# A change to a kernel

A Trainium2 kernel in Tile. Each change is traced through the code before it is run; then its result is given, and at the end why.

## The inputs

From the reference program:

~~~python
D_MODEL = 1024
BATCH = 1
SEQ = 256
DEPTH = 2
SSM_WIDTH = D_MODEL // 4
SSM_GROUP = 16
SSM_GROUPS = SSM_WIDTH // SSM_GROUP
SSM_STATE = 64
HEAD_DIM = 64
DSA_HEADS = (3 * D_MODEL // 8) // HEAD_DIM
DSA_WIDTH = DSA_HEADS * HEAD_DIM
DSA_LATENT = 2 * HEAD_DIM
IDX_HEADS = 4
IDX_DIM = 64
TOPK_MAX = 256
FOX_HEADS = (3 * D_MODEL // 8) // HEAD_DIM
FOX_WIDTH = FOX_HEADS * HEAD_DIM
REL_BUCKETS = 32
REL_MAX_EXACT = 16
REL_MAX_DIST = 128
FFN_HIDDEN = 2816
BLOCK_Q = 128
EPS = 1e-6
NEG = -1e30
IN_SPLITS = (SSM_WIDTH, DSA_WIDTH, DSA_LATENT, IDX_HEADS * IDX_DIM, IDX_DIM, IDX_HEADS,
             FOX_WIDTH, FOX_WIDTH, FOX_WIDTH, FOX_HEADS, D_MODEL, D_MODEL, D_MODEL)
IN_WIDTH = sum(IN_SPLITS)
kernel_name = 'hybrid_s5_dsa_fox_gated_block'
~~~

The reference program's inputs, by name, type and shape:

~~~text
x: float32 [1, 256, 1024]
ffn1_norm: float32 [2, 1024]
ffn1_w_gate: float32 [2, 1024, 2816]
ffn1_w_up: float32 [2, 1024, 2816]
ffn1_w_down: float32 [2, 2816, 1024]
mix_norm: float32 [2, 1024]
w_in: float32 [2, 1024, 5322]
ssm_lambda_re: float32 [2, 16, 64]
ssm_lambda_im: float32 [2, 16, 64]
ssm_log_dt: float32 [2, 16]
ssm_b_re: float32 [2, 16, 64, 16]
ssm_b_im: float32 [2, 16, 64, 16]
ssm_c_re: float32 [2, 16, 16, 64]
ssm_c_im: float32 [2, 16, 16, 64]
ssm_d: float32 [2, 256]
ssm_w_glu: float32 [2, 256, 512]
dsa_kv_norm: float32 [2, 128]
dsa_w_uk: float32 [2, 128, 64]
dsa_w_uv: float32 [2, 128, 64]
rel_bias: float32 [32, 6]
fox_b_f: float32 [2, 6]
w_branch_ssm: float32 [2, 256, 1024]
w_branch_dsa: float32 [2, 384, 1024]
w_branch_fox: float32 [2, 384, 1024]
w_out: float32 [2, 1024, 1024]
ffn2_norm: float32 [2, 1024]
ffn2_w_gate: float32 [2, 1024, 2816]
ffn2_w_up: float32 [2, 1024, 2816]
ffn2_w_down: float32 [2, 2816, 1024]
final_norm: float32 [1024]
~~~

## The kernel

This version passes the check below. Parts that the changes do not touch are left out, as marked.

~~~python
import math
from contextlib import ExitStack
import numpy as np
import concourse.bass as bass
import concourse.tile as tile
from concourse import mybir
F32 = mybir.dt.float32
F32R = mybir.dt.float32r
I32 = mybir.dt.int32
AF = mybir.ActivationFunctionType
OP = mybir.AluOpType
AX = mybir.AxisListType
PSUM = bass.MemoryType.PSUM
DRAM = bass.MemoryType.DRAM
P = 128
T = 256
D = 1024
KT = D // P
F = 2816
FK = F // P
L = 2
H = 6
HD = 64
TOPK = 64
NEG = -1e30
EPS = 1e-6
MAGIC = 12582912.0
U0, QB0, X0, QC0, V0, G0 = 0, 256, 640, 1092, 1860, 2250
CKV, QI, KI, WI, XW = 0, 128, 384, 448, 452
FC, VW = 384, 390
C_FFN1, C_MIX, C_FFN2, C_KV, C_D, C_LRE, C_LIM, C_DT, C_N = 0, 16, 32, 48, 50, 54, 70, 86, 102
ORDER = [("gate", "dsa", 0), ("gate", "dsa", 1), ("gate", "fox", 0), ("gate", "fox", 1), ("gate", "ssm", 0),
         ("branch", "dsa", 0), ("branch", "fox", 0), ("gate", "ssm", 1),
         ("glu", "ssm", 0), ("branch", "dsa", 1), ("branch", "ssm", 0), ("branch", "fox", 1), ("branch", "ssm", 1)]
GATE = {"ssm": 0, "dsa": 1, "fox": 2}
BRANCH_K = {"ssm": 2, "dsa": 3, "fox": 3}
RAW_BUFS = 4
HI_AHEAD = 4
LO_AHEAD = 3
HI_FORCE = 2
LO_FORCE = 1
LATENCY = 0.2
SAME = 0.13
TICK = 1.5
FEED = 0.3
BACKLOG = 1.5
PREP = 0.0
EAGER = 0.0
PACE = 20.0
ST_BUFS = 3
SPILL = 1.0, 1.5
def f_chunks():
    return [(c, min(512, F - c)) for c in range(0, F, 512)]
def plan(a):
    units = []
    def add(w, k0, nk, c0, n):
        k = k0
        while k < k0 + nk:
            m = min(2 if len(units) > 1 else 1, k0 + nk - k)
            units.append((w[k * P:(k + m) * P, c0:c0 + n].rearrange("(k p) c -> p k c", p=P), m, n))
            k += m
    def ffn(l, which):
        wg, wu, wd = (a[f"{which}_w_{n}"][l] for n in ("gate", "up", "down"))
        for i, (c0, n) in enumerate(f_chunks()):
            order = [(wg, 0), (wu, 0), (wg, 4), (wu, 4)] if i == 0 else [(wg, 0), (wg, 4), (wu, 0), (wu, 4)]
            for w, k0 in order:
                add(w, k0, 4, c0, n)
        for d in range(2):
            for k0 in range(0, FK, 4):
                add(wd, k0, min(4, FK - k0), d * 512, 512)
    def mix(l):
        w = a["w_in"][l]
# ... lines 73 to 94 left out
class Clock:
    def __init__(self):
        self.t = dict.fromkeys(("pe", "dve", "act", "pool", "dma"), 0.0)
        self.done = {}
    def ready(self, ap, eng=None):
        t, by = self.done.get(ap.tensor.name, (0.0, eng))
        return t + (SAME if by == eng else LATENCY)
    def put(self, eng, cost, outs, ins):
        start = max([self.t[eng]] + [self.ready(x, eng) for x in ins])
        self.t[eng] = start + cost
        for x in outs:
            self.done[x.tensor.name] = start + cost + (1.8 if eng == "dma" else 0), eng
    def after(self, eng, t):
        self.t[eng] = max(self.t[eng], t)
    def late(self, eng, cost, out, src):
        self.t[eng] += 1.0
        self.done[out.tensor.name] = max(self.t[eng], self.ready(src)) + cost + 1.8, "dma"
    @staticmethod
    def cost(eng, op, out, aps, kw):
# ... lines 114 to 116 left out
        if eng == "pe":
            if op == "transpose":
                return 0.107
            return (4 if aps[1].dtype == F32 else 1) * max(n / 2380, out.shape[0] / 1200)
        scalars = sum(x.shape[1:] == (1,) or list(x.shape[1:]) == [1] for x in aps[2:])
        if eng == "act":
            return 0.05 + n / 1200 + 0.045 * scalars + (0.13 if "accum_out" in kw else 0)
# ... lines 124 to 132 left out
    def __init__(self, eng, name, clock):
        self.eng, self.name, self.clock = eng, name, clock
# ... lines 135 to 154 left out
    def __init__(self, nc, clock):
        self.tensor = Engine(nc.tensor, "pe", clock)
        self.vector = Engine(nc.vector, "dve", clock)
        self.scalar = Engine(nc.scalar, "act", clock)
        self.gpsimd = Engine(nc.gpsimd, "pool", clock)
        self.sync = Engine(nc.sync, "sp", clock)
BANK = "bank"
class Trunk:
    def __init__(self, ctx, tc, a, out):
# ... lines 164 to 167 left out
        pool = lambda **kw: ctx.enter_context(tc.tile_pool(**kw))
# ... lines 169 to 178 left out
        self.bg, self.wait, self.rank, self.due, self.backlog = [], {}, {}, {}, {}
        self.spill = False
        self.units = plan(a)
        self.raw, self.split_tiles, self.freed = {}, {}, {}
        self.n_dma = self.n_hi = self.n_lo = self.n_used = 0
    def bank_free(self):
        return self.tcount - 3 not in self.tlive
    def talloc(self):
        i = self.tcount
        assert self.bank_free(), "a scratch bank is still held"
        self.tcount += 1
        t = self.tp.tile([P, 512], F32, tag="t", name="ps_t")
        self.tlive[i] = t
        return i, t
    def bank(self):
        yield BANK
        return self.talloc()
    def tfree(self, i):
        del self.tlive[i]
    def spawn(self, gen, rank=0, backlog=BACKLOG):
        self.rank[gen] = rank
        self.wait[gen] = None
        self.due[gen], self.backlog[gen] = math.inf, backlog
        self.bg.append(gen)
        return gen
    def urgency(self, g):
        return self.rank[g] if self.clock.t["pe"] < self.due[g] else 0
    def step(self, g):
        self.now = g
        try:
            self.wait[g] = next(g)
        except StopIteration:
            self.bg.remove(g)
    def blocked(self, g):
        w = self.wait[g]
        if w is BANK:
            return not self.bank_free()
        return not w() if callable(w) else w in self.bg
    def when(self, g):
        w = self.wait[g]
        return self.clock.ready(w) if isinstance(w, bass.AP) else 0.0
    def feed(self):
        now, ready = self.clock.t["pe"] + FEED, self.clock.ready
        while self.n_hi < min(self.n_used + HI_AHEAD, self.n_dma) and ready(self.raw[self.n_hi]) <= now:
            self.feed_hi(self.n_hi + 1)
        while self.n_lo < min(self.n_used + LO_AHEAD, self.n_hi) and ready(self.split_tiles[self.n_lo]) <= now:
            self.feed_lo(self.n_lo + 1)
    def tick(self):
        t = self.clock.t
        now = t["pe"]
        while t["pe"] < now + TICK:
            self.feed()
            for g in sorted(self.bg, key=self.urgency):
                if not self.blocked(g) and self.when(g) <= t["pe"] + EAGER and max(t["dve"], t["act"]) <= now + self.backlog[g]:
                    self.step(g)
                    break
            else:
                return
    def finish(self, *gens):
        while any(g in self.bg for g in gens):
            left = [g for g in gens if g in self.bg and not self.blocked(g)]
            left += [g for g in self.bg if g not in gens and not self.blocked(g)]
            assert left, "no generator can go on"
            self.step(min(left, key=lambda g: (g not in gens, self.when(g))))
    def feed_dma(self, upto):
        while self.n_dma < min(upto, len(self.units)):
            ap, nk, n = self.units[self.n_dma]
            t = self.rawp.tile([P, 2, 512], F32, tag="raw", name="raw")
            self.clock.after("dma", self.freed.get(self.n_dma - RAW_BUFS, 0.0))
            self.nc.sync.dma_start(t[:, :nk, :n], ap)
            self.raw[self.n_dma] = t
            self.n_dma += 1
    def feed_hi(self, upto):
        while self.n_hi < min(upto, len(self.units)):
            i = self.n_hi
            _, nk, n = self.units[i]
            self.feed_dma(i + 1)
            hi = self.piecep.tile([P, 2, 512], F32R, tag="hi", name="hi", bufs=HI_AHEAD + 1)
            self.nc.scalar.activation(hi[:, :nk, :n], self.raw[i][:, :nk, :n], AF.Copy)
            self.split_tiles[i] = hi
            self.n_hi += 1
    def feed_lo(self, upto):
        nc = self.nc
        while self.n_lo < min(upto, len(self.units)):
# ... lines 263 to 266 left out
            lo = self.piecep.tile([P, 2, 512], F32R, tag="lo", name="lo", bufs=LO_AHEAD + 1)
# ... lines 268 to 288 left out
    def acc(self, n=2):
        return [self.accp.tile([P, 512], F32, tag="acc", name="ps_acc") for _ in range(n)]
    def mm_tok(self, ps, xs, k0, nk, n, first, last):
        mm = self.nc.tensor.matmul
        for k, hi, lo in self.weights(nk, n):
            k += k0
            xh, xl = xs(k)
            for t in range(2):
                c = slice(t * P, t * P + P)
                mm(ps[t][:, :n], xh[:, c], hi, start=k == first, stop=False)
                mm(ps[t][:, :n], xh[:, c], lo, start=False, stop=False)
                mm(ps[t][:, :n], xl[:, c], hi, start=False, stop=k == last)
                if t == 0:
                    self.tick()
    def mm_col(self, ps, xs, k0, nk, n, first, last):
        mm = self.nc.tensor.matmul
        for k, hi, lo in self.weights(nk, n):
            k += k0
            xh, xl = xs(k)
            for i in range(n // P):
                c = slice(i * P, i * P + P)
                o = ps[i // 2][:, (i % 2) * T:(i % 2) * T + T]
                mm(o, hi[:, c], xh, start=k == first and i % 2 == 0, stop=False, skip_group_check=True)
                mm(o, hi[:, c], xl, start=False, stop=False, skip_group_check=True)
                mm(o, lo[:, c], xh, start=False, stop=k == last, skip_group_check=True)
                if i == 1:
                    self.tick()
    def hx(self, k):
        hi, lo = self.hT[k // 4]
        return hi[:, k % 4], lo[:, k % 4]
    def ts(self, o, i, s1, s2=None, op0=OP.mult, op1=None, eng=None):
        eng = eng or self.nc.vector
        if op1 is None:
            eng.tensor_scalar(o, i, s1, None, op0=op0)
        else:
            eng.tensor_scalar(o, i, s1, s2, op0=op0, op1=op1)
    def scale_rows(self, o, i, s):
        if self.clock.t["act"] < self.clock.t["dve"]:
            self.nc.scalar.activation(o, i, AF.Copy, scale=s)
        else:
            self.ts(o, i, s)
    def copy(self, o, i):
        if self.clock.t["act"] < self.clock.t["dve"]:
            self.nc.scalar.activation(o, i, AF.Copy)
        else:
            self.nc.vector.tensor_copy(o, i)
    def rsqrt(self, y, v, between=None):
        w = v.shape[1]
        m = self.small.tile([P, 2], F32, tag="rsqm", name="rsqm")[:, :w]
        t = self.small.tile([P, 2], F32, tag="rsqt", name="rsqt")[:, :w]
        self.ts(y.bitcast(I32), v.bitcast(I32), -0.5, 1597463007.0, OP.mult, OP.add)
        self.ts(m, v, -0.5)
        c = [slice(i, i + 1) for i in range(w)]
        for n in range(3):
            if n == 2 and between:
                between()
            for i in c:
                self.ts(t[:, i], y[:, i], y[:, i], m[:, i], OP.mult, OP.mult)
            for i in c:
                self.ts(y[:, i], t[:, i], 1.5, y[:, i], OP.add, OP.mult)
    def poly(self, q, z, coefs):
        self.ts(q, z, coefs[0])
        for i, c in enumerate(coefs[1:]):
            self.nc.vector.scalar_tensor_tensor(q, q, float(c), z, op0=OP.add, op1=OP.mult)
            if i % 3 == 2:
                yield
    def exp(self, o, x, tmp):
        nf, r, q = tmp
        stt = self.nc.vector.scalar_tensor_tensor
        self.ts(r, x, -87.0, 88.0, OP.max, OP.min)
        self.ts(nf, r, 1.4426950408889634, MAGIC, OP.mult, OP.add)
        self.ts(nf, nf, MAGIC, None, OP.subtract)
        yield
        stt(r, nf, -0.693359375, r, op0=OP.mult, op1=OP.add)
        stt(r, nf, 2.12194440e-4, r, op0=OP.mult, op1=OP.add)
        yield from self.poly(q, r, [1 / 40320, 1 / 5040, 1 / 720, 1 / 120, 1 / 24, 1 / 6, 0.5, 1.0])
        self.ts(nf.bitcast(I32), nf, 127.0, 8388608.0, OP.add, OP.mult)
        stt(o, q, 1.0, nf, op0=OP.add, op1=OP.mult)
        yield
    def sincos(self, s, c, x, tmp):
        nf, r, z, q = tmp
        stt, tt = self.nc.vector.scalar_tensor_tensor, self.nc.vector.tensor_tensor
        self.ts(nf, x, 1 / math.pi, MAGIC, OP.mult, OP.add)
        self.ts(nf, nf, MAGIC, None, OP.subtract)
        yield
        stt(r, nf, -3.140625, x, op0=OP.mult, op1=OP.add)
        stt(r, nf, -9.67025756835938e-4, r, op0=OP.mult, op1=OP.add)
        stt(r, nf, -6.277114152908325e-7, r, op0=OP.mult, op1=OP.add)
        yield
        self.ts(q, nf, 0.5, MAGIC, OP.mult, OP.add)
        self.ts(q, q, MAGIC, 2.0, OP.subtract, OP.mult)
        tt(nf, nf, q, op=OP.subtract)
        yield
        tt(nf, nf, nf, op=OP.mult)
        self.ts(nf, nf, -2.0, 1.0, OP.mult, OP.add)
        tt(z, r, r, op=OP.mult)
        yield
        f = math.factorial
        yield from self.poly(q, z, [1 / f(13), -1 / f(11), 1 / f(9), -1 / f(7), 1 / f(5), -1 / f(3)])
        stt(s, q, 1.0, r, op0=OP.add, op1=OP.mult)
        tt(s, s, nf, op=OP.mult)
        yield
        yield from self.poly(q, z, [-1 / f(14), 1 / f(12), -1 / f(10), 1 / f(8), -1 / f(6), 1 / f(4), -0.5])
        stt(c, q, 1.0, nf, op0=OP.add, op1=OP.mult)
        yield
    def squares(self, src, ch, ss, ts=(0, 1)):
        for t in ts:
            j = self.small.tile([P, 512], F32, tag="junk", name="junk", bufs=1)
            self.nc.scalar.activation(j, src[:, t, ch * 512:ch * 512 + 512], AF.Square, accum_out=ss[:, t, ch:ch + 1])
        if ch == 0:
            self.ts(ss[:, :, 0], ss[:, :, 0], 1.0 / D, EPS, OP.mult, OP.add)
    def rstd_of(self, ss):
        v = self.small.tile([P, 2], F32, tag="var", name="var")
        r = self.small.tile([P, 2], F32, tag="rstd", name="rstd")
        self.nc.vector.scalar_tensor_tensor(v, ss[:, :, 1], 1.0 / D, ss[:, :, 0], op0=OP.mult, op1=OP.add)
        self.rsqrt(r, v)
        return r
    def norm_T(self, src, gcol, hT):
# ... lines 407 to 409 left out
        for b in range(2):
            i, ps = yield from self.bank()
            for j in range(2):
                k = 2 * b + j
                for t in range(2):
                    nc.tensor.transpose(ps[:, j * T + t * P:j * T + t * P + P], src[:, t, k * P:k * P + P], self.ident)
            yield ps
            if gcol is None:
                h, lw = hi[:, 2 * b:2 * b + 2], lo[:, 2 * b:2 * b + 2]
                p3 = ps.rearrange("p (k t) -> p k t", k=2)
# ... lines 420 to 430 left out
    def new_hT(self, ch):
        return tuple(self.hpool.tile([P, 4, T], F32R, tag=f"h{ch}{n}", name=f"h{ch}{n}") for n in "hl")
    def chunk_done(self, ps, ch, scale, nxt):
# ... lines 434 to 440 left out
        self.squares(x, ch, self.ss)
        if nxt is None:
            for t in range(2):
                c = slice(ch * 512, ch * 512 + 512)
                nc.vector.tensor_tensor(self.y[:, t, c], x[:, t, c], self.fn[:, c], op=OP.mult)
            return None
        self.nexthT[ch] = self.new_hT(ch)
        return self.spawn(self.norm_T(x[:, :, ch * 512:ch * 512 + 512], nxt + 4 * ch, self.nexthT[ch]), -1)
    def last_chunk(self, ps, xs):
        nc, x, y = self.nc, self.x, self.y
        mm = nc.tensor.matmul
        tiles = list(self.weights(4, 512))
        for t in range(2):
            c = slice(t * P, t * P + P)
            for k, hi, lo in tiles:
                xh, xl = xs(FK - 4 + k)
                mm(ps[t], xh[:, c], hi, start=False, stop=False)
                mm(ps[t], xh[:, c], lo, start=False, stop=False)
                mm(ps[t], xl[:, c], hi, start=False, stop=k == 3)
        o = self.out.rearrange("b (t p) d -> p (b t) d", p=P)
        h = slice(512, D)
        c1, c2 = slice(0, 384), slice(384, D)
        def add(t):
            nc.vector.scalar_tensor_tensor(x[:, t, h], ps[t], 0.5, x[:, t, h], op0=OP.mult, op1=OP.add)
            self.squares(x, 1, self.ss, (t,))
        add(0)
        for t in range(2):
            nc.vector.tensor_tensor(y[:, t, h], x[:, t, h], self.fn[:, h], op=OP.mult)
            v = self.small.tile([P, 2], F32, tag="var", name="var")[:, :1]
            r = self.small.tile([P, 2], F32, tag="rstd", name="rstd")[:, :1]
            nc.vector.scalar_tensor_tensor(v, self.ss[:, t, 1:2], 1.0 / D, self.ss[:, t, 0:1], op0=OP.mult, op1=OP.add)
            self.rsqrt(r, v, (lambda: add(1)) if t == 0 else None)
            nc.scalar.activation(y[:, t, c1], y[:, t, c1], AF.Copy, scale=r)
            nc.scalar.dma_start(o[:, t, c1], y[:, t, c1])
            self.ts(y[:, t, c2], y[:, t, c2], r)
            nc.sync.dma_start(o[:, t, c2], y[:, t, c2])
    def new_ss(self):
        self.ss = self.small.tile([P, 2, 2], F32, tag="ss", name="ss")
        self.nexthT = [None, None]
    def ffn(self, nxt):
        nc, tc = self.nc, self.tc
# ... lines 482 to 484 left out
        with tc.tile_pool(name="ffn", bufs=1) as pool:
            ath = pool.tile([P, FK, T], F32R, name="ath")
            atl = pool.tile([P, FK, T], F32R, name="atl")
            rstd = None
            pend = None
            def up_T(act, k0, nk):
                yield act
                for b in range(0, nk, 2):
                    i, ps = yield from self.bank()
                    for j in range(2):
                        for t in range(2):
# ... lines 496 to 503 left out
            for ci, (c0, n) in enumerate(f_chunks()):
# ... lines 505 to 522 left out
                s = pool.tile([P, 2, 512], F32, tag="s", name="s")
                act = pool.tile([P, 2, 512], F32, tag="act", name="act", bufs=2)
# ... lines 525 to 537 left out
                pend = self.spawn(up_T(act, c0 // P, n // P), -1)
            ax = lambda k: (ath[:, k], atl[:, k])
            gens = []
            for d in range(2):
                ps = self.acc()
                last = nxt is None and d == 1
                for k0 in range(0, FK - 4 if last else FK, 2):
                    if d == 0 and k0 + 2 > FK - 2:
# ... lines 546 to 552 left out
    def mix(self, l, nxt):
# ... lines 554 to 558 left out
        with tc.tile_pool(name="mix", bufs=1) as pool:
            self.mp = pool
            self.wuk = pool.tile([P, P], F32, name="wuk")
            self.wuv = pool.tile([P, HD], F32, name="wuv")
            self.bf = pool.tile([P, H], F32, name="bf")
# ... lines 564 to 568 left out
            px = self.acc()
            self.mm_tok(px, self.hx, 0, 4, XW, 0, 7)
            pu = self.acc(1)
            self.mm_col(pu, self.hx, 0, 4, 256, 0, 7)
            self.finish(*self.h_gens)
            rstd = self.rstd_of(ss)
            rhalf = pool.tile([P, 2], F32, name="rhalf")
            self.ts(rhalf, rstd, 0.5)
            diag = pool.tile([P, 2, P], F32, tag="kd", name="diag")
            for t in range(2):
                self.ts(diag[:, t], self.ident, rstd[:, t:t + 1])
            self.mm_tok(px, self.hx, 4, 4, XW, 0, 7)
            i, ps = self.talloc()
            nc.tensor.matmul(ps[:, :T], self.ones, diag.rearrange("p t q -> p (t q)"), start=True, stop=True)
            rb = pool.tile([P, 384], F32, tag="bm", name="rb")[:, :T]
            rb8 = pool.tile([P, 384], F32, tag="fm", name="rb8")[:, :T]
            nc.vector.tensor_copy(rb, ps[:, :T])
            self.ts(rb8, rb, 0.125)
            self.tfree(i)
            xs = pool.tile([P, 2, XW], F32, tag="bl1", name="xs")
            for t in range(2):
                nc.scalar.activation(xs[:, t], px[t][:, :XW], AF.Copy, scale=rstd[:, t:t + 1])
            self.mm_col(pu, self.hx, 4, 4, 256, 0, 7)
            uT = pool.tile([P, 2, T], F32, tag="hh", name="uT", bufs=2)
            self.scaled(uT, [pu[0]], rb, 2)
            gen_x = self.spawn(self.indexer(l, xs), 2)
            gen_s = self.spawn(self.ssm(l, uT), 4)
            vs = pool.tile([P, 2, VW], F32, name="vs")
            pv = self.acc()
            for k0 in (0, 4):
                self.mm_tok(pv, self.hx, k0, 4, VW, 0, 7)
            for t in range(2):
                nc.scalar.activation(vs[:, t], pv[t][:, :VW], AF.Copy, scale=rstd[:, t:t + 1])
            gen_g = self.spawn(self.forget(l, vs), 1)
            qbT = pool.tile([P, 3, T], F32, name="qbT")
            pq = self.acc()
            for k0 in (0, 4):
                self.mm_col(pq, self.hx, k0, 4, 384, 0, 7)
            self.scaled(qbT, pq, rb8, 3)
            self.qbT = qbT
            qcT = pool.tile([P, 3, T], F32, name="qcT")
            kcT = pool.tile([P, 3, T], F32, name="kcT")
            pq = self.acc()
            for k0 in (0, 4):
                self.mm_col(pq, self.hx, k0, 4, 512, 0, 7)
            pk = self.acc(1)
            self.scaled(qcT[:, 0:2], pq[:1], rb8, 2)
            nc.vector.tensor_tensor(qcT[:, 2], pq[1][:, :T], rb8, op=OP.mult)
            nc.vector.tensor_tensor(kcT[:, 0], pq[1][:, T:], rb, op=OP.mult)
            for k0 in (0, 4):
                self.mm_col(pk, self.hx, k0, 4, 256, 0, 7)
            self.scaled(kcT[:, 1:3], pk, rb, 2)
            gen_f = self.spawn(self.fox(gen_g, qcT, kcT, vs), 3)
            gate, merged, left = {}, [None, None], [3, 3]
            mgens = []
            self.new = [None, None]
            for kind, name, d in ORDER:
                if kind == "gate":
                    g = gate[name, d] = pool.tile([P, 2, 512], F32, tag="gate", name="gate", bufs=5)
                    pg = self.acc()
                    for k0 in (0, 4):
                        self.mm_tok(pg, self.hx, k0, 4, 512, 0, 7)
                    for t in range(2):
                        nc.scalar.activation(g[:, t], pg[t], AF.Tanh, scale=rhalf[:, t:t + 1])
                    continue
                if kind == "glu":
                    self.finish(gen_s)
                    self.ssm_T = self.glu()
                    continue
                if name != "ssm":
                    self.finish(*((gen_x,) if name == "dsa" else (gen_g, gen_f)))
                hi, lo = getattr(self, f"{name}_T")
                nk = BRANCH_K[name]
                pb = self.acc()
                self.mm_tok(pb, lambda k: (hi[:, k], lo[:, k]), 0, nk, 512, 0, nk - 1)
                g = gate[name, d]
                left[d] -= 1
                for t in range(2):
                    nc.vector.scalar_tensor_tensor(g[:, t], g[:, t], 1.0, pb[t], op0=OP.add, op1=OP.mult)
                    if merged[d] is not None:
                        m = merged[d][:, t]
                        (nc.gpsimd if left[d] else nc.vector).tensor_tensor(m, m, g[:, t], op=OP.add)
                if merged[d] is None:
                    merged[d] = g
                if not left[d]:
                    self.new[d] = self.new_hT(d)
                    mgens.append(self.spawn(self.norm_T(merged[d], None, self.new[d]), -1))
            self.hT = self.new
            po = [self.acc(), self.acc()]
# ... lines 658 to 665 left out
    def scaled(self, o, ps, r, n):
        for i in range(0, n, 2):
            m = min(2, n - i)
            self.nc.vector.tensor_tensor(o[:, i:i + m], ps[i // 2][:, :m * T].rearrange("p (k t) -> p k t", t=T),
                                         r.unsqueeze(1).to_broadcast([P, m, T]), op=OP.mult)
    PARTS = ((slice(0, P), 0, P), (slice(P, 384), 1, T))
    def indexer(self, l, xs):
        nc, pool = self.nc, self.mp
        stt = nc.vector.scalar_tensor_tensor
        kd = pool.tile([P, 2, 2, HD], F32, tag="kd", name="kd")
        nc.vector.tensor_copy(kd, xs[:, :, KI:KI + HD].unsqueeze(2).to_broadcast([P, 2, 2, HD]))
        wi = pool.tile([P, 2, 4], F32, name="wi")
        self.ts(wi, xs[:, :, WI:WI + 4], 0.5)
        yield xs
        i, ps = yield from self.bank()
        for h in range(2):
            for t in range(2):
                nc.tensor.transpose(ps[:, h * T + t * P:h * T + t * P + P], xs[:, t, QI + h * P:QI + h * P + P], self.ident)
        yield ps
        qk = pool.tile([P, 3, T], F32, tag="bh2", name="qk")
        qiT, kiT = qk[:, :2], qk[:, 2]
        nc.scalar.activation(qiT, ps.rearrange("p (k t) -> p k t", k=2), AF.Copy, scale=0.125)
        self.tfree(i)
        yield kd
        i, ps = yield from self.bank()
        for t in range(2):
            nc.tensor.transpose(ps[:, t * P:t * P + P], kd[:, t].rearrange("p a b -> p (a b)"), self.ident)
        yield ps
        nc.scalar.activation(kiT, ps[:, :T], AF.Copy)
        self.tfree(i)
        yield kiT
        score = pool.tile([P, 384], F32, tag="pt1", name="score", bufs=2)
        for h in range(4):
            i, ps = yield from self.bank()
            r = slice(h % 2 * HD, h % 2 * HD + HD)
            nc.tensor.matmul(ps[:, P:384], qiT[r, h // 2, P:T], kiT[r, :], start=True, stop=True)
            nc.tensor.matmul(ps[:, 0:P], qiT[r, h // 2, 0:P], kiT[r, 0:P], start=True, stop=True)
            yield ps
            rel = pool.tile([P, 384], F32, tag="st1", name="rel", bufs=ST_BUFS)
            nc.scalar.activation(rel, ps[:, :384], AF.Relu)
            self.tfree(i)
            for c, t, n in self.PARTS:
                b = self.ccm[:, T - n:] if h == 0 else score[:, c]
                stt(score[:, c], rel[:, c], wi[:, t, h:h + 1], b, op0=OP.mult, op1=OP.add)
        sc = pool.tile([P, 2], F32, name="sc")
        for t in range(2):
            j = self.small.tile([P, 512], F32, tag="junk", name="junk", bufs=1)
            nc.scalar.activation(j[:, :P], xs[:, t, CKV:CKV + P], AF.Square, accum_out=sc[:, t:t + 1])
        latent = self.spawn(self.latent(l, xs, sc), 1)
        for rd in range(TOPK // 8):
            for c, t, n in self.PARTS:
                m8 = pool.tile([P, 8], F32, tag="m8", name="m8", bufs=2)
                nc.vector.max(m8, score[:, c])
                nc.vector.match_replace(score[:, c], m8, score[:, c], -3e38)
                yield
        madd = pool.tile([P, 384], F32, name="madd")
        self.ts(madd, score, -2e38, NEG, OP.is_gt, OP.mult)
        def bias(h):
            bm = pool.tile([P, 384], F32, tag="bm", name="bm")
            for c, t, n in self.PARTS:
                nc.gpsimd.tensor_tensor(bm[:, c], madd[:, c], self.biasT[:, h, T - n:], op=OP.add)
            return bm
        yield latent
        yield from self.attend(self.qbT, lambda h, r: self.kdT[r, :], bias, lambda h, t: self.vd[:, t], "1")
    def latent(self, l, xs, sc):
        nc, pool = self.nc, self.mp
        self.ts(sc, sc, 1.0 / P, EPS, OP.mult, OP.add)
        rc = pool.tile([P, 2], F32, name="rc")
        self.rsqrt(rc, sc)
        yield
        cn = pool.tile([P, 2, P], F32, tag="kd", name="cn")
        for t in range(2):
            self.ts(cn[:, t], xs[:, t, CKV:CKV + P], rc[:, t:t + 1])
        yield cn
        i, ps = yield from self.bank()
        for t in range(2):
            nc.tensor.transpose(ps[:, t * P:t * P + P], cn[:, t], self.ident)
        yield ps
        cT = pool.tile([P, T], F32, tag="kd", name="cT")
        nc.scalar.activation(cT, ps[:, :T], AF.Copy, scale=self.cols[:, C_KV + l:C_KV + l + 1])
        self.tfree(i)
        yield cT
        i, ps = yield from self.bank()
        nc.tensor.matmul(ps[:, :T], self.wuk, cT, start=True, stop=True)
        for t in range(2):
            nc.tensor.matmul(ps[:, T + t * HD:T + t * HD + HD], cT[:, t * P:t * P + P], self.wuv, start=True, stop=True)
        yield ps
        self.kdT = pool.tile([P, T], F32, name="kdT")
        nc.scalar.activation(self.kdT, ps[:, :T], AF.Copy)
        self.vd = pool.tile([P, 2, HD], F32, name="vd")
        nc.scalar.activation(self.vd, ps[:, T:T + P].rearrange("p (t d) -> p t d", t=2), AF.Copy)
        self.tfree(i)
    def attend(self, qT, keys, bias, vals, s):
        nc, pool = self.nc, self.mp
        hi = pool.tile([P, 3, T], F32R, tag=f"bh{s}", name="bh")
        lo = pool.tile([P, 3, T], F32R, tag=f"bl{s}", name="bl")
        setattr(self, "dsa_T" if s == "1" else "fox_T", (hi, lo))
        scored, used = [], [0]
        def scores():
            bm = bias(0)
            for h in range(H):
                p, r = h // 2, slice(h % 2 * HD, h % 2 * HD + HD)
                k = keys(h, r)
                yield lambda: h < used[0] + ST_BUFS
                i, ps = yield from self.bank()
                nc.tensor.matmul(ps[:, P:384], qT[r, p, P:T], k, start=True, stop=True)
                nc.tensor.matmul(ps[:, 0:P], qT[r, p, 0:P], k[:, 0:P], start=True, stop=True)
                yield ps
                x = pool.tile([P, 384], F32, tag=f"st{s}", name="st", bufs=ST_BUFS)
                mn, rs = (pool.tile([P, 2], F32, tag=f"{n}{s}", name=n, bufs=4) for n in ("mn", "rs"))
                for c, t, n in self.PARTS:
                    nc.vector.tensor_tensor_reduce(x[:, c], ps[:, c], bm[:, c], -1.0, 3e38, OP.add, OP.min, mn[:, t:t + 1])
                self.tfree(i)
                bm = bias(h + 1) if h + 1 < H else None
                for c, t, n in self.PARTS:
                    nc.scalar.activation(x[:, c], x[:, c], AF.Exp, scale=-1.0, bias=mn[:, t:t + 1], accum_out=rs[:, t:t + 1])
                scored.append((x, rs))
        self.spawn(scores(), self.rank[self.now])
        pt = []
        for h in range(H):
            yield lambda: len(scored) > h
            st, rs = scored[h]
            yield st
            ri = pool.tile([P, 2], F32, tag=f"ri{s}", name="ri", bufs=2)
            nc.vector.reciprocal(ri, rs)
            for c, t, n in self.PARTS:
                self.scale_rows(st[:, c], st[:, c], ri[:, t:t + 1])
            yield st
            i, ps = yield from self.bank()
            for b in range(3):
                nc.tensor.transpose(ps[:, b * P:b * P + P], st[:, b * P:b * P + P], self.ident)
            used[0] += 1
            yield ps
            x = pool.tile([P, 384], F32, tag=f"pt{s}", name="pt", bufs=2)
            self.copy(x, ps[:, :384])
            self.tfree(i)
            pt.append(x)
            if h % 2 == 0:
                continue
            yield x
            i, ps = yield from self.bank()
            for e in range(2):
                r = slice(e * HD, e * HD + HD)
                v, x = h - 1 + e, pt[h - 1 + e]
                nc.tensor.matmul(ps[r, 0:T], vals(v, 0), x[:, 0:T], start=True, stop=False, skip_group_check=True,
                                 tile_position=(0, e * HD))
                nc.tensor.matmul(ps[r, P:T], vals(v, 1), x[:, T:384], start=False, stop=True, skip_group_check=True,
                                 tile_position=(0, e * HD))
            yield ps
            nc.scalar.activation(hi[:, h // 2], ps[:, :T], AF.Copy)
            nc.vector.tensor_tensor(lo[:, h // 2], ps[:, :T], hi[:, h // 2].bitcast(F32), op=OP.subtract)
            self.tfree(i)
    def forget(self, l, vs):
        nc, pool = self.nc, self.mp
        tt, stt = nc.vector.tensor_tensor, nc.vector.scalar_tensor_tensor
        tmp = [pool.tile([P, 2, H], F32, name=f"ft{i}") for i in range(6)]
        f, e, z = tmp[:3]
        yield vs
        tt(f, vs[:, :, FC:FC + H], self.bf.unsqueeze(1).to_broadcast([P, 2, H]), op=OP.add)
        self.ts(z, f, -1.0)
        tt(z, z, f, op=OP.min)
        yield
        yield from self.exp(e, z, tmp[3:])
        self.ts(z, e, 2.0, None, OP.add)
        nc.vector.reciprocal(z, z)
        tt(z, z, e, op=OP.mult)
        yield
        tt(tmp[3], z, z, op=OP.mult)
        yield from self.poly(tmp[4], tmp[3], [1 / 15, 1 / 13, 1 / 11, 1 / 9, 1 / 7, 1 / 5, 1 / 3])
        stt(z, tmp[4], 1.0, z, op0=OP.add, op1=OP.mult)
        self.ts(f, f, 0.0, None, OP.min)
        stt(f, z, -2.0, f, op0=OP.mult, op1=OP.add)
        yield f
        i, ps = yield from self.bank()
        for t in range(2):
            nc.tensor.transpose(ps[:H, t * P:t * P + P], f[:, t], self.ident)
        yield ps
        cum = pool.tile([H, T], F32, name="cum")
        self.ts(cum, ps[:H, :T], -1.0)
        self.tfree(i)
        nc.vector.tensor_tensor_scan(cum, self.ones[:H, 0:1].to_broadcast([H, T]), cum, 0.0, op0=OP.mult, op1=OP.add)
        scr = self.dram.tile([H, T], F32, name="cumd")
        nc.gpsimd.dma_start(scr, cum)
        self.negcum = self.spread(scr, 0)
        self.cumd = scr
        yield cum
        i, ps = yield from self.bank()
        for t in range(2):
            nc.tensor.transpose(ps[:, t * H:t * H + H], cum[:, t * P:t * P + P], self.ident[:H, :H])
        yield ps
        self.cumq = pool.tile([P, 2, H], F32, name="cumq")
        self.ts(self.cumq, ps[:, :2 * H].rearrange("p (t h) -> p t h", t=2), -1.0)
        self.tfree(i)
        yield self.negcum
    def spread(self, scr, p):
        n = self.mp.tile([P, 2, T], F32, tag="negcum", name="negcum")
        self.nc.gpsimd.dma_start(n, bass.AP(tensor=scr.tensor, offset=scr.offset + 2 * p * T, ap=[[0, P], [T, 2], [1, T]]))
        return n
    def fox(self, before, qcT, kcT, vs):
        nc, pool = self.nc, self.mp
        yield before
        yield kcT
        def bias(h):
            if h % 2 == 0 and h:
                self.negcum = self.spread(self.cumd, h // 2)
            bm = pool.tile([P, 384], F32, tag="fm", name="fm")
            for c, t, n in self.PARTS:
                nc.gpsimd.tensor_tensor(bm[:, c], self.ccm[:, T - n:], self.cumq[:, t, h:h + 1].to_broadcast([P, n]), op=OP.add)
                nc.gpsimd.tensor_tensor(bm[:, c], bm[:, c], self.negcum[:, h % 2, :n], op=OP.add)
            return bm
        yield from self.attend(qcT, lambda h, r: kcT[r, h // 2, :], bias, lambda h, t: vs[:, t, h * HD:h * HD + HD], "2")
    def ssm(self, l, uT):
        nc, pool = self.nc, self.mp
        tt, gt = nc.vector.tensor_tensor, nc.gpsimd.tensor_tensor
        y = self.yp.tile([P, 2, T], F32, tag="y", name="ps_y")
        uh = pool.tile([P, 2, T], F32R, name="uh")
        ul = pool.tile([P, 2, T], F32R, name="ul")
        bx, cx, mag, cs, sn = self.bx, self.cx, self.mag, self.cs, self.sn
        two = [P, 2, T]
        pend = []
        yield uT
        nc.scalar.activation(uh, uT, AF.Copy)
        yield uh
        tt(ul, uT, uh.bitcast(F32), op=OP.subtract)
        gen, begin = self.now, self.clock.t["pe"]
        for n, c in enumerate((0, 4, 1, 5, 2, 6, 3, 7)):
            self.due[gen] = begin + n * PACE
            if n % 2 == 0:
                us = pool.tile([96, 2, T], F32R, name="us")
# ... lines 895 to 898 left out
                yield us
            i, ps = yield from self.bank()
            for j in range(2):
                nc.tensor.matmul(ps[:, j * T:j * T + T], bx[:, j, c, :], us[:, c // 4], start=True, stop=True)
            yield ps
            t1 = pool.tile(two, F32, tag="t1", name="t1")
            t2 = pool.tile(two, F32, tag="t2", name="t2")
            w = pool.tile(two, F32, tag="w", name="w", bufs=2)
# ... lines 907 to 918 left out
            g1 = pool.tile(two, F32, tag="g1", name="g1")
            g2 = pool.tile(two, F32, tag="g2", name="g2")
            hh = pool.tile(two, F32, tag="hh", name="hh", bufs=2)
# ... lines 922 to 933 left out
        v = pool.tile(two, F32, tag="t1", name="v")
        q = pool.tile(two, F32, tag="t2", name="q")
# ... lines 936 to 942 left out
        tt(q, q, v, op=OP.mult)
# ... lines 944 to 947 left out
    def halves(self, v):
        hi = self.mp.tile([P, 2, T], F32R, tag="hh", name="ah", bufs=2)
        lo = self.mp.tile([P, 2, T], F32R, tag="w", name="al", bufs=2)
        self.nc.scalar.activation(hi, v, AF.Copy, scale=0.5)
        self.nc.vector.scalar_tensor_tensor(lo, v, 0.5, hi.bitcast(F32), op0=OP.mult, op1=OP.subtract)
        return hi, lo
    def ssm_out(self, y, cx, c, hh):
        r = slice(32 * (c % 4), 32 * (c % 4) + 32)
        for j in range(2):
            self.nc.tensor.matmul(y[r, c // 4, :], cx[j][:, c, :], hh[:, j], start=j == 0, stop=j == 1,
                                  tile_position=(0, 32 * (c % 4)))
    def glu(self):
        nc, pool = self.nc, self.mp
        pz = self.acc()
        self.mm_col(pz, lambda k: (self.geT[0][:, k], self.geT[1][:, k]), 0, 2, 512, 0, 1)
        th = pool.tile([P, 2, T], F32, tag="t2", name="th")
        v = pool.tile([P, 2, T], F32, tag="t1", name="av")
        nc.scalar.activation(th, pz[1].rearrange("p (k t) -> p k t", k=2), AF.Tanh, scale=0.5)
        nc.vector.scalar_tensor_tensor(v, th, 1.0, pz[0].rearrange("p (k t) -> p k t", k=2), op0=OP.add, op1=OP.mult)
        return self.halves(v)
    def prep_once(self, pool, begun):
        yield begun
        nc = self.nc
        tt = nc.vector.tensor_tensor
        W = 16
        t3 = [pool.tile([P, W], F32, name=f"e{i}") for i in range(3)]
        dt = pool.tile([P, W], F32, name="dt")
        lr, li = self.cols[:, C_LRE:C_LRE + W], self.cols[:, C_LIM:C_LIM + W]
        yield from self.exp(dt, self.cols[:, C_DT:C_DT + W], t3)
        x = pool.tile([P, W], F32, name="lrdt")
        tt(x, lr, dt, op=OP.mult)
        self.mag = self.const.tile([P, W], F32, name="mag")
        yield from self.exp(self.mag, x, t3)
        ang = pool.tile([P, 8, W], F32, name="ang")
        tt(ang[:, 0], li, dt, op=OP.mult)
# ... lines 983 to 986 left out
        self.er = self.const.tile([P, 8, W], F32, name="er")
        self.ei = self.const.tile([P, 8, W], F32, name="ei")
        t4 = [pool.tile([P, 8, W], F32, name=f"sc{i}") for i in range(4)]
        yield from self.sincos(self.ei, self.er, ang, t4)
        nr, ni, den, t = (pool.tile([P, W], F32, name=n) for n in ("nr", "ni", "den", "t16"))
        tt(nr, self.mag, self.er[:, 0], op=OP.mult)
        self.ts(nr, nr, 1.0, None, OP.subtract)
        tt(ni, self.mag, self.ei[:, 0], op=OP.mult)
        yield
        tt(den, lr, lr, op=OP.mult)
        tt(t, li, li, op=OP.mult)
        tt(den, den, t, op=OP.add)
        nc.vector.reciprocal(den, den)
        yield
        self.sr = self.const.tile([P, W], F32, name="sr")
        self.si = self.const.tile([P, W], F32, name="si")
# ... lines 1003 to 1008 left out
    def loads(self, begun):
        yield begun
        self.nc.sync.dma_start(self.ccm, self.a["c_causal"])
        yield
        self.nc.sync.dma_start(self.x, self.a["x"].rearrange("b (t p) d -> p (b t) d", p=P))
    def prep_bias(self, pool, begun):
        nc = self.nc
        yield begun
        oh = pool.tile([32, 384], F32, name="oh")
        rel = pool.tile([32, H], F32, name="relb")
        anti = pool.tile([P, P], F32, name="anti")
# ... lines 1020 to 1022 left out
        yield anti
        i, ps = yield from self.bank()
        nc.tensor.matmul(ps[:H, :384], rel, oh, start=True, stop=True)
        yield ps
        r = pool.tile([H, 384], F32, name="relrow")
        nc.vector.tensor_copy(r, ps[:H, :384])
        self.tfree(i)
        scr = self.dram.tile([H, 384], F32, name="reld")
        nc.gpsimd.dma_start(scr, r)
        toe = pool.tile([P, H, T], F32, name="toe")
        nc.gpsimd.dma_start(toe, bass.AP(tensor=scr.tensor, offset=scr.offset, ap=[[1, P], [384, H], [1, T]]))
        yield toe
        for h in range(0, H, 2):
            i, ps = yield from self.bank()
            nc.tensor.matmul(ps, anti, toe[:, h:h + 2].rearrange("p h k -> p (h k)"), start=True, stop=True)
            yield ps
            nc.vector.tensor_tensor(self.biasT[:, h:h + 2], ps.rearrange("p (h k) -> p h k", h=2),
                                    self.ccm.unsqueeze(1).to_broadcast([P, 2, T]), op=OP.add)
            self.tfree(i)
    def prep_layer(self, l, pool, first=None):
        nc, a = self.nc, self.a
        tt = nc.vector.tensor_tensor
        yield first
        self.bx = self.const.tile([96, 2, 8, P], F32R, tag="bx", name="bx")
        raw = pool.tile([P, KT, T], F32, tag="sq", name="bxraw")[:96]
        raw = raw.rearrange("p k t -> p (k t)").rearrange("p (j c n) -> p j c n", j=2, c=8)
        nc.gpsimd.dma_start(raw, a["l_b"][l])
        cT = pool.tile([P, 2, 8, 16], F32, name="cT")
        nc.gpsimd.dma_start(cT, a["l_c"][l])
        self.cx = [self.const.tile([P, 8, 32], F32, tag=f"cx{j}", name="cx") for j in range(2)]
# ... lines 1053 to 1062 left out
        p1, p2 = (pool.tile([P, 8, 16], F32, name=f"cp{j}") for j in range(2))
# ... lines 1064 to 1075 left out
        self.cs = self.const.tile([P, 8, T], F32, tag="cs", name="cs")
        self.sn = self.const.tile([P, 8, T], F32, tag="sn", name="sn")
        nc.gpsimd.memset(self.cs[:, :, 0:1], 1.0)
        nc.gpsimd.memset(self.sn[:, :, 0:1], 0.0)
        tmp = pool.tile([P, 8, P], F32, name="dbl")
        gt = nc.gpsimd.tensor_tensor
        for k in range(8):
# ... lines 1083 to 1086 left out
            gt(c1, c0, er, op=OP.mult)
            gt(tmp[:, :, :n], s0, ei, op=OP.mult)
            gt(c1, c1, tmp[:, :, :n], op=OP.subtract)
            gt(s1, s0, er, op=OP.mult)
            gt(tmp[:, :, :n], c0, ei, op=OP.mult)
            gt(s1, s1, tmp[:, :, :n], op=OP.add)
            yield
    def first_T(self, xT, k):
        hi, lo = (n[:, k % 4] for n in self.nexthT[k // 4])
        g = self.cols[:, C_FFN1 + k:C_FFN1 + k + 1]
        self.nc.scalar.activation(hi, xT[:, k], AF.Copy, scale=g)
        self.nc.vector.scalar_tensor_tensor(lo, xT[:, k], g, hi.bitcast(F32), op0=OP.mult, op1=OP.subtract)
    def first_rstd(self, xT, sq):
# ... lines 1100 to 1104 left out
        for n in (4, 2, 1):
            gt(sq[:, :n], sq[:, :n], sq[:, n:2 * n], op=OP.add)
        yield lambda: self.n_used > 5
        i, ps = yield from self.bank()
        for t in range(2):
            nc.tensor.matmul(ps[:, t:t + 1], sq[:, 0, t * P:t * P + P], self.ones[:, 0:1], start=True, stop=True)
        v = self.small.tile([P, 2], F32, tag="var", name="var")
        self.rstd1 = self.small.tile([P, 2], F32, tag="rstd", name="rstd")
# ... lines 1113 to 1116 left out
    def run(self):
        nc, tc, a = self.nc, self.tc, self.a
        cst = self.const
        self.cols = cst.tile([P, C_N], F32, name="cols")
        nc.sync.dma_start(self.cols, a["l_cols"])
        self.x = cst.tile([P, 2, D], F32, name="x")
        self.ident = cst.tile([P, P], F32, name="ident")
        self.ones = cst.tile([P, P], F32, name="ones")
        nc.vector.memset(self.ones, 1.0)
        warm = cst.tile([P, 1], F32, name="warm")
        nc.scalar.activation(warm, self.ones[:, 0:1], AF.Silu)
        self.ccm = cst.tile([P, T], F32, name="ccm")
        self.biasT = cst.tile([P, H, T], F32, name="biasT")
        self.new_ss()
        self.h_gens, self.s_gens = [], []
        for l in range(L):
            with tc.tile_pool(name="prep", bufs=1) as pp:
                gens = []
                if l == 0:
                    xT = pp.tile([P, KT, T], F32, name="xT")
                    sq = pp.tile([P, KT, T], F32, tag="sq", name="sq")
# ... lines 1138 to 1141 left out
                    for k in range(KT):
                        self.first_T(xT, k)
                        if k < 4:
                            self.feed_lo(min(k + 1, LO_AHEAD))
                    nc.gpsimd.dma_start(self.ident, a["c_ident"])
                    self.s_gens = [self.spawn(self.first_rstd(xT, sq))]
                    begun = lambda: self.n_used > 7
                    self.spawn(self.loads(begun), -1)
                    gens += [self.spawn(self.prep_once(pp, begun), 0, PREP), self.spawn(self.prep_bias(pp, begun), 0, PREP)]
                gens.append(self.spawn(self.prep_layer(l, pp, *gens[:1]), 0, PREP))
                self.ffn(C_MIX + 8 * l)
                self.finish(*gens)
            self.spill = True
            self.mix(l, C_FFN2 + 8 * l)
            self.spill = False
            if l == L - 1:
                self.fn, self.y = self.late("fin", [P, D]), self.late("y", [P, 2, D])
                nc.gpsimd.dma_start(self.fn, a["final_norm"].rearrange("(o d) -> o d", o=1).partition_broadcast(P))
            self.ffn(C_FFN1 + 8 * (l + 1) if l + 1 < L else None)
        assert self.n_used == len(self.units)
    def late(self, name, shape):
        return self.ctx.enter_context(self.tc.tile_pool(name=name, bufs=1)).tile(shape, F32, name=name + "_t")
def trunk(tc, out, **a):
    with ExitStack() as ctx:
        t = Trunk(ctx, tc, a, out)
        ctx.enter_context(tc.manual_schedule())
        t.run()
def constants():
    p = np.arange(P)
    k = np.arange(T)
    d = np.maximum(255 - np.arange(384), 0)
    big = 16 + (np.log(np.maximum(d, 1).astype(np.float32) / np.float32(16)) / np.float32(math.log(8)) * np.float32(16)).astype(np.int32)
    bucket = np.where(d < 16, d, np.minimum(big, 31))
    return {
        "c_ident": np.eye(P, dtype=np.float32),
        "c_anti": np.ascontiguousarray(np.eye(P, dtype=np.float32)[::-1]),
        "c_causal": np.where(k[None, :] - P > p[:, None], np.float32(NEG), np.float32(0)),
        "c_buckets": (bucket[None, :] == np.arange(32)[:, None]).astype(np.float32),
    }
def layouts(inputs):
# ... lines 1182 to 1186 left out
    for j, n in enumerate(("ssm_b_re", "ssm_b_im")):
        v = g[n].reshape(L, 8, 2, HD, 16)
        for q in range(2):
            b[:, :, q, :, j, :, q, :] = v[:, None, :, q].transpose(0, 1, 4, 2, 3)
    c = np.stack([g[n].reshape(L, 8, 2, 16, HD).transpose(0, 2, 4, 1, 3).reshape(L, P, 8, 16)
                  for n in ("ssm_c_re", "ssm_c_im")], axis=2)
# ... lines 1193 to 1198 left out
LAID_OUT = ("ffn1_norm", "mix_norm", "ffn2_norm", "dsa_kv_norm", "ssm_d", "ssm_lambda_re", "ssm_lambda_im", "ssm_log_dt",
            "ssm_b_re", "ssm_b_im", "ssm_c_re", "ssm_c_im")
def arguments(inputs):
    return {**{n: v for n, v in inputs.items() if n not in LAID_OUT}, **constants(), **layouts(inputs)}
def kernel(**inputs):
    import concourse.bacc as _bacc
    import concourse.tile as _tile
    from concourse.bass_utils import run_bass_kernel_spmd as _run
    nc = _bacc.Bacc("TRN2", target_bir_lowering=False, num_devices=1)
    arrays, args = {}, {}
    for name, v in arguments(inputs).items():
        v = np.ascontiguousarray(v)
        arrays[f"in_{name}_dram"] = v
        args[name] = nc.dram_tensor(f"in_{name}_dram", v.shape, mybir.dt.from_np(v.dtype), kind="ExternalInput").ap()
    out = nc.dram_tensor("out_0_dram", (1, T, D), F32, kind="ExternalOutput").ap()
# ... lines 1214 to 1218 left out
~~~

## The check

Each version is built for the chip and then run in the instruction-level simulator with its race detector on. The run must end, and the outputs must be finite and agree with the reference within bounds. A version can fail by a data race, a semaphore race, a deadlock, NaN or inf, wrong values, a read of memory that it has not written, or a refusal by the build. The simulator fills memory that was never written with NaN and refuses most reads of bytes that still belong to an earlier tile. Tile gives a tile its slot at its first write; tiles of one tag take their slots in the order in which the code first writes them, while other ready work may be reordered; a deadlock over slots is found when the kernel is built. The race detector takes semaphore waits and drains, with what follows from them, as order. Queue order serves between TensorE's matmuls and transposes, except in the row-tile case below; on another engine it does not order a compute instruction's write after an earlier compute instruction's read, whatever the distance. It also counts as data races, when nothing orders them, two engines on one PSUM bank and 32-partition quadrant, reads included; two matmuls from different row tiles of one tiling mode into one bank and quadrant; and two Pool instructions in which different Q7 cores both read or both write the same 16 partitions, the cores being counted from each operand's start partition. A wait on an engine's compute instruction covers its earlier compute instructions. Most reads of SBUF or PSUM bytes last written under another tensor's name are refused, padding included.

## Change 1, to the kernel above

~~~diff
--- before.py
+++ after.py
@@ -346,12 +346,12 @@
                 self.ts(t[:, i], y[:, i], y[:, i], m[:, i], OP.mult, OP.mult)
             for i in c:
                 self.ts(y[:, i], t[:, i], 1.5, y[:, i], OP.add, OP.mult)
-    def poly(self, q, z, coefs):
+    def poly(self, q, z, coefs, slow=False):
         self.ts(q, z, coefs[0])
         for i, c in enumerate(coefs[1:]):
+            if slow or i % 3 == 2:
+                yield q if slow else None
             self.nc.vector.scalar_tensor_tensor(q, q, float(c), z, op0=OP.add, op1=OP.mult)
-            if i % 3 == 2:
-                yield
     def exp(self, o, x, tmp):
         nf, r, q = tmp
         stt = self.nc.vector.scalar_tensor_tensor
@@ -591,6 +591,7 @@
             self.mm_col(pu, self.hx, 4, 4, 256, 0, 7)
             uT = pool.tile([P, 2, T], F32, tag="hh", name="uT", bufs=2)
             self.scaled(uT, [pu[0]], rb, 2)
+            self.rows_read = self.qk_read = False
             gen_x = self.spawn(self.indexer(l, xs), 2)
             gen_s = self.spawn(self.ssm(l, uT), 4)
             vs = pool.tile([P, 2, VW], F32, name="vs")
@@ -618,6 +619,7 @@
             for k0 in (0, 4):
                 self.mm_col(pk, self.hx, k0, 4, 256, 0, 7)
             self.scaled(kcT[:, 1:3], pk, rb, 2)
+            self.rows_read = True
             gen_f = self.spawn(self.fox(gen_g, qcT, kcT, vs), 3)
             gate, merged, left = {}, [None, None], [3, 3]
             mgens = []
@@ -707,6 +709,7 @@
             for c, t, n in self.PARTS:
                 b = self.ccm[:, T - n:] if h == 0 else score[:, c]
                 stt(score[:, c], rel[:, c], wi[:, t, h:h + 1], b, op0=OP.mult, op1=OP.add)
+        self.qk_read = True
         sc = pool.tile([P, 2], F32, name="sc")
         for t in range(2):
             j = self.small.tile([P, 512], F32, tag="junk", name="junk", bufs=1)
@@ -726,6 +729,7 @@
                 nc.gpsimd.tensor_tensor(bm[:, c], madd[:, c], self.biasT[:, h, T - n:], op=OP.add)
             return bm
         yield latent
+        yield lambda: self.rows_read
         yield from self.attend(self.qbT, lambda h, r: self.kdT[r, :], bias, lambda h, t: self.vd[:, t], "1")
     def latent(self, l, xs, sc):
         nc, pool = self.nc, self.mp
@@ -818,22 +822,27 @@
     def forget(self, l, vs):
         nc, pool = self.nc, self.mp
         tt, stt = nc.vector.tensor_tensor, nc.vector.scalar_tensor_tensor
-        tmp = [pool.tile([P, 2, H], F32, name=f"ft{i}") for i in range(6)]
-        f, e, z = tmp[:3]
+        f, e, z, z2, q = (pool.tile([P, 2, H], F32, name=f"ft{i}") for i in range(5))
         yield vs
         tt(f, vs[:, :, FC:FC + H], self.bf.unsqueeze(1).to_broadcast([P, 2, H]), op=OP.add)
-        self.ts(z, f, -1.0)
-        tt(z, z, f, op=OP.min)
-        yield
-        yield from self.exp(e, z, tmp[3:])
+        yield f
+        stt(z, f, -1.0, f, op0=OP.mult, op1=OP.min)
+        yield z
+        nc.scalar.activation(e, z, AF.Exp)
+        yield e
         self.ts(z, e, 2.0, None, OP.add)
+        yield z
         nc.vector.reciprocal(z, z)
+        yield z
         tt(z, z, e, op=OP.mult)
-        yield
-        tt(tmp[3], z, z, op=OP.mult)
-        yield from self.poly(tmp[4], tmp[3], [1 / 15, 1 / 13, 1 / 11, 1 / 9, 1 / 7, 1 / 5, 1 / 3])
-        stt(z, tmp[4], 1.0, z, op0=OP.add, op1=OP.mult)
         self.ts(f, f, 0.0, None, OP.min)
+        yield z
+        tt(z2, z, z, op=OP.mult)
+        yield z2
+        yield from self.poly(q, z2, [1 / 15, 1 / 13, 1 / 11, 1 / 9, 1 / 7, 1 / 5, 1 / 3], True)
+        yield q
+        stt(z, q, 1.0, z, op0=OP.add, op1=OP.mult)
+        yield z
         stt(f, z, -2.0, f, op0=OP.mult, op1=OP.add)
         yield f
         i, ps = yield from self.bank()
@@ -864,6 +873,7 @@
     def fox(self, before, qcT, kcT, vs):
         nc, pool = self.nc, self.mp
         yield before
+        yield lambda: self.qk_read
         yield kcT
         def bias(h):
             if h % 2 == 0 and h:
~~~

### Trace

1. The hunks, in order.
- `poly`: new argument `slow`; the yield moves in front of the `scalar_tensor_tensor`. No tile changes.
- `mix`, first hunk: `self.rows_read = self.qk_read = False` before the spawns of `indexer` and `ssm`.
- `mix`, second hunk: `self.rows_read = True` after the last read of `rb` (tag `bm`) and `rb8` (tag `fm`).
- `indexer`: `self.qk_read = True` after the four head trips that read `qk` (tag `bh2`).
- `indexer`: `yield lambda: self.rows_read` before `attend(..., "1")` (tags `bm`, `bh1`, `bl1`, `st1`, `pt1`).
- `forget`: five tiles `ft0..ft4` of [128, 2, 6] fp32 instead of six; one fused `stt`; a ScalarE `Exp` instead of `self.exp`; `min(f, 0)` moved up; more yields.
- `fox`: `yield lambda: self.qk_read` before `attend(..., "2")` (tags `fm`, `bh2`, `bl2`, `st2`, `pt2`, `negcum`).

2. `poly` with `slow=False`. Are the instructions the same? For `exp`, `coefs[1:]` has 7 entries, i = 0..6. The old code yielded after i = 2 and 5; the new code yields `None` before them. Each trip still issues one `scalar_tensor_tensor(q, q, c, z)`. `blocked` evaluates `None in self.bg`, which is False. `exp` and `sincos` in `prep_once` hold no scratch bank around `poly`. Only the interleaving of the trace moves.

3. `poly` with `slow=True`. Seven coefficients give `ts(q, z2, 1/15)` and then i = 0..5, each preceded by `yield q`. Is an access pattern a legal thing to yield? `blocked` falls to `w in self.bg`, `when` tests `isinstance(w, bass.AP)` and calls `clock.ready(w)`, which reads `ap.tensor.name`. `q` is a pool tile of the same kind as `f` in the retained `yield f`, and it is written by `ts` before the first yield. The list `bg` holds generators only, so the membership test is False. Closed.

4. Values in `forget`, traced for one element.
- `f = vs[FC:FC+H] + bf`.
- `stt(z, f, -1.0, f, op0=OP.mult, op1=OP.min)` is min(-f, f) = -|f|, equal to the two old lines.
- `e = exp(z)`, in (0, 1].
- `z = e + 2`, then `1/z`, then `z * e`: z = e/(e+2), in (0, 1/3].
- `self.ts(f, f, 0.0, None, OP.min)` overwrites `f`. Does an earlier need for the raw `f` remain? Its only reader is the `stt` above; the next reader is the final `stt(f, z, -2.0, f)`, which wants min(f, 0).
- `z2 = z*z`; `q = z2/3 + z2²/5 + ... + z2⁷/15`; `z = (q+1)*z` = atanh(z); 2·atanh(e/(e+2)) = ln(1+e).
- f = 0: e = 1, z = 1/3, result -0.6931. f = 3: e = 0.0498, z = 0.0243, result -0.0486. f = -3: -3 - 0.0486. All are log-sigmoid.

Each of `f`, `e`, `z`, `z2`, `q` is written whole under its own name before its first read.

5. The new ScalarE instruction. `nc.scalar.activation(e, z, AF.Exp)` has fp32 SBUF operands on 128 partitions, 12 elements each, no pointer operand. It reads `z` after a VectorE write, and VectorE then overwrites `z` with `self.ts(z, e, 2.0, ...)`. That write reads `e`, so it waits on the activation's completion, and Tile tracks the write-after-read as well. Its ScalarE neighbours include the copies into `vs` and `qiT`, the `Relu` into `rel` and `Square`, none touching `ft*`. The Trainium skill, "ScalarE: Activation LUTs", states that the back end places a table load before an activation that needs one. The fused `stt` reads two SBUF inputs, both `f`, both starting at partition 0, so the quadrant hang does not arise. The removed `self.exp` carried only waits on its own three temporaries and on `z` and `e`.

6. Accuracy. The same page measures `exp` at up to about 187 ULP, roughly 2e-5 relative. The error in ln(1+e) is at most 2e-5 · e/(1+e) ≤ 1e-5 per token. The scan sums 256 tokens, so a logit bias `cumq + negcum` errs by at most about 3e-3 if every error has one sign, and by far less with mixed signs; long spans also carry a heavy decay. The bound of the check is not printed. This is a possible F, small in size.

7. Flag `qk_read`. `qk` and `attend`'s `hi` share tag `bh2` with one slot (`mix` pool, `bufs=1`). `hi` is first written by `nc.scalar.activation(hi[:, h // 2], ...)` at h = 1, and needs `qk` released. The last readers of `qk` are the matmuls of h = 3, traced before `self.qk_read = True`. `fox` now creates `hi` only afterwards, so the slot order is `qk`, then `bh`. The attribute is set at the start of every `mix`, before `fox` is spawned, so layer 1 resets it.

8. Flag `rows_read`. `bias(0)` in the indexer writes `bm`, in the slot of `rb`. The last read of `rb` is `self.scaled(kcT[:, 1:3], pk, rb, 2)`, the line before the flag is raised. `rb8` (tag `fm`) is last read at `qcT[:, 2]`, before `fox` is spawned. `self.qbT` is also assigned before the flag. Both slots are free of future readers when the bias tiles are written.

9. Can the build-time scheduler stall on the new waits? `indexer` blocks on `rows_read` only during `tick`, which returns when nothing is ready. The first `finish(gen_x)` is at `("branch", "dsa", 0)`, after the flag is True. `fox` blocks on `qk_read`, which `gen_x` raises without waiting on `fox`; `finish(gen_g, gen_f)` follows `finish(gen_x)`. Neither wait is made with a scratch bank held: `tfree(i)` precedes both. `assert left` cannot fire through them.

10. Scratch banks under the new interleaving. `bank_free` tests `tcount - 3 not in tlive`: allocation 3 needs 0 freed, allocation 4 needs 1 freed. Each holder yields `ps`, which never blocks, and then calls `tfree`. The direct `self.talloc()` in `mix` comes before `forget` is spawned; the `poly` shift reaches only the prep generators, which `self.finish(*gens)` ends before `mix`. The clock does shift slightly, and the lines of `ffn`, `weights` and `norm_T` that depend on it are left out.

11. Remaining shared tags under a moved `forget`.
- `kd`: `diag`, `kd`, `cn`, `cT` follow one chain, `mix` then `indexer` then `latent`.
- `bl1`: `xs` is last read in `latent`; `yield latent` precedes `attend`'s `lo`.
- `st1`: `rel` uses 3 slots for h = 0..3, each read in the step that writes it; `st` comes later.
- `pt1`: `score` is last read by `madd` before any `pt`.
- `negcum`, one slot: `spread(scr, 0)` in `forget`; `bias(0)` and `bias(1)` read it; `bias(2)` spreads pair 1, `bias(4)` pair 2, each after the earlier readers are traced. `yield before` keeps `fox` behind the end of `forget`.

`forget` touches none of the `ssm` tags. Space shrinks by one small tile.

12. Weighing. No step found a fault certain on any schedule. The possible ones are a slot cycle or build assertion from the shifted interleaving (steps 10, 11), which the two flags narrow rather than widen, and then the `Exp` error of step 6. The riskiest new access is the VectorE overwrite of `z` after the ScalarE read, closed by `self.ts(z, e, 2.0, None, OP.add)` depending on `e`; the riskiest slot is `bh2`, closed by `yield lambda: self.qk_read`. The version is expected to pass.

Verdict before the run: it passes the check (chance of passing: 88 in 100).

### Result

The version passed the check.

## Why change 1 passed

A near version deadlocked:

~~~text
DeadlockException: Deadlock detected!
Tile bm_2622 (needed by I-2623, InstTensorTensor from kernel.py::152) is waiting for a slot of tag 'bm' (without tag= or offset=, a tile's tag is its name) of pool 'mix' (bufs=1); all of that tag's slots are held by rb_2001.
Tile raw_2659 (needed by I-2660, InstDMACopy from kernel.py::152) is waiting for a slot of tag 'raw' (without tag= or offset=, a tile's tag is its name) of pool 'raw' (bufs=4); all of that tag's slots are held by raw_2551, raw_2569, raw_2594, raw_2615.
If the tiles on a line above must be live at the same time, raise bufs= for their tag or give some of them another tag.
  line 1219, in kernel: with _tile.TileContext(nc) as tc:
~~~

From that version to this one:

~~~diff
--- before.py
+++ after.py
@@ -592,4 +592,5 @@
             uT = pool.tile([P, 2, T], F32, tag="hh", name="uT", bufs=2)
             self.scaled(uT, [pu[0]], rb, 2)
+            self.rows_read = self.qk_read = False
             gen_x = self.spawn(self.indexer(l, xs), 2)
             gen_s = self.spawn(self.ssm(l, uT), 4)
@@ -619,4 +620,5 @@
                 self.mm_col(pk, self.hx, k0, 4, 256, 0, 7)
             self.scaled(kcT[:, 1:3], pk, rb, 2)
+            self.rows_read = True
             gen_f = self.spawn(self.fox(gen_g, qcT, kcT, vs), 3)
             gate, merged, left = {}, [None, None], [3, 3]
@@ -708,4 +710,5 @@
                 b = self.ccm[:, T - n:] if h == 0 else score[:, c]
                 stt(score[:, c], rel[:, c], wi[:, t, h:h + 1], b, op0=OP.mult, op1=OP.add)
+        self.qk_read = True
         sc = pool.tile([P, 2], F32, name="sc")
         for t in range(2):
@@ -727,4 +730,5 @@
             return bm
         yield latent
+        yield lambda: self.rows_read
         yield from self.attend(self.qbT, lambda h, r: self.kdT[r, :], bias, lambda h, t: self.vd[:, t], "1")
     def latent(self, l, xs, sc):
@@ -870,4 +874,5 @@
         nc, pool = self.nc, self.mp
         yield before
+        yield lambda: self.qk_read
         yield kcT
         def bias(h):
~~~

The weakest place is tag `bm` in pool `mix`, which has one slot. `rb = pool.tile([P, 384], F32, tag="bm", name="rb")` holds that slot until its last read, `self.scaled(kcT[:, 1:3], pk, rb, 2)`. The indexer's `bias(0)` writes `bm` into the same slot. The deciding rule comes from the check and the message: a tile gets its slot at its first write, and the message shows that `bm` cannot get it while `rb` still holds it.

`yield lambda: self.rows_read`, with `self.rows_read = True` placed after that last read, keeps `attend`, and so `bias(0)`, from being traced while a read of `rb` is still to come.

The near version lacks these lines. Its message shows `bm_2622` waiting on `rb_2001`, and `raw_2659` waiting on four held `raw` slots. The message does not print the cycle. Likely the GpSimd write I-2623 was traced ahead of the last read of `rb`; under `tc.manual_schedule()` work behind it stalled, the `raw` slots were not freed, and `pk`, which that read needs, got no weights.

The kernel before the change had no flag: only the modelled `Clock` timing kept `bias(0)` late, and the new yields in `forget` and `poly` likely moved it. The pass is the simulator's; a chip was not run.

The trace in hindsight. Step 8 decided it: it paired `bm` with `rb`, named the last read and the flag after it. It treated the flag as a safeguard and did not see that the new interleaving needed it; the near run shows that.

Step 6 is false in one detail: the page gives 187 ULP as computed from the tables over [-10,10] and measures 165 ULP on the chip over [1,2); the estimate of roughly 2e-5 stands. Step 12 misjudged the risk: it called `bh2` the riskiest slot, while the near version's message names `bm`. The other steps hold.

Step 6 rested on an unprinted bound, and step 10 on left-out lines of `ffn`, `weights` and `norm_T`. Step 5's "Tile tracks the write-after-read" was asserted without a quoted line; the dependence on `e` closes it anyway.

The pass settles the bank assertion and slot cycles, and, for these inputs in the simulator, the `Exp` error. Whether `qk_read` (step 7) is needed alone was not run.

To carry over. When a change moves yields or instruction costs in a kernel whose trace order comes from a modelled clock, list each one-slot tag shared between the main code and a spawned generator. Find the line that holds the later tile's first write behind the earlier tile's last read; timing alone is not such a line.
